# A change to a kernel

A Trainium2 kernel in raw Bass. Each change is traced through the code before it is run; then its result is given, and at the end why.

## The inputs

From the reference program:

~~~python
D_MODEL = 1024
BATCH = 1
SEQ = 256
DEPTH = 2
HEAD_DIM = 64
N_HEADS = D_MODEL // HEAD_DIM
MIX_WIDTH = N_HEADS * HEAD_DIM
H_FOX = 5
H_MOBA = 5
H_DIL = N_HEADS - H_FOX - H_MOBA
ROT_DIM = HEAD_DIM // 4
ROPE_THETA = 500000.0
Q_BLOCK = 128
FORGET_BIAS_INIT = 3.0
MOBA_BLOCK = 256
MOBA_TOPK = 3
MOBA_Q_CHUNK = 16
DIL_PATTERNS = ((128, 1), (512, 4), (2048, 16))
BAND_BLOCK = 128
D_FF = 3584
N_EXPERTS = 8
TOP_K = 2
MOE_ROW_BLOCK = 256
EPS = 1e-6
kernel_name = "hymba_fox_moba_dilated_moe"
_drawn_inputs = setup_inputs
def setup_inputs(seed: int = 0) -> dict:
    key = jax.random.key(seed)
    ks = iter(jax.random.split(key, 64))
    def nrm(shape, scale):
        return jax.random.normal(next(ks), shape, jnp.float32) * scale
    def gain(n):
        return 1.0 + nrm((n,), 0.02)
    inp = {"x": nrm((BATCH, SEQ, D_MODEL), 1.0)}
    for l in range(DEPTH):
        p = "l%d_" % l
        inp[p + "norm_mix"] = gain(D_MODEL)
        inp[p + "w_in"] = nrm((D_MODEL, 3 * MIX_WIDTH + H_FOX), D_MODEL ** -0.5)
        inp[p + "b_f"] = FORGET_BIAS_INIT + nrm((H_FOX,), 0.5)
        inp[p + "mix_gain"] = gain(MIX_WIDTH)
        inp[p + "w_out"] = nrm((MIX_WIDTH, D_MODEL), MIX_WIDTH ** -0.5)
        inp[p + "norm_ffn"] = gain(D_MODEL)
        if l % 2 == 0:
            inp[p + "w1"] = nrm((D_MODEL, D_FF), D_MODEL ** -0.5)
            inp[p + "w3"] = nrm((D_MODEL, D_FF), D_MODEL ** -0.5)
            inp[p + "w2"] = nrm((D_FF, D_MODEL), D_FF ** -0.5)
        else:
            inp[p + "w_router"] = nrm((D_MODEL, N_EXPERTS), D_MODEL ** -0.5)
            inp[p + "we1"] = nrm((N_EXPERTS, D_MODEL, D_FF), D_MODEL ** -0.5)
            inp[p + "we3"] = nrm((N_EXPERTS, D_MODEL, D_FF), D_MODEL ** -0.5)
            inp[p + "we2"] = nrm((N_EXPERTS, D_FF, D_MODEL), D_FF ** -0.5)
    inp["final_norm"] = gain(D_MODEL)
    return inp
def setup_inputs(seed=0):
    import zlib
    import numpy as np
    out = dict(_drawn_inputs(seed))
    spreads = {}
    factors = {'l1_norm_mix': 2.827, 'l1_norm_ffn': 2.845, 'final_norm': 2.986}
    for name, (base, spread) in spreads.items():
        noise = np.random.default_rng([zlib.crc32(name.encode()), seed]).standard_normal(out[name].shape)
        drawn = base * np.exp(spread * noise) if base else spread * noise
        out[name] = __import__('jax').numpy.asarray(drawn.astype(out[name].dtype))
    for name, factor in factors.items():
        out[name] = (out[name] * factor).astype(out[name].dtype)
    return out
~~~

## The kernel

This version passes the check below. Parts that the changes do not touch are left out, as marked.

~~~python
import concourse.bass as bass
from concourse import mybir
from contextlib import ExitStack
F32 = mybir.dt.float32
F32R = mybir.dt.float32r
I32 = mybir.dt.int32
U32 = mybir.dt.uint32
ALU = mybir.AluOpType
ACT = mybir.ActivationFunctionType
AX = mybir.AxisListType.X
P = 128
D = 1024
S = 256
HD = 64
NH = 16
H_FOX = 5
H_MOBA = 5
F = 3584
NE = 8
EPS = 1e-6
TT = S // P
KD = D // P
# ... lines 23 to 25 left out
GROUP = WIDE
# ... lines 27 to 36 left out
CAP = P
SCATTER_BANKS = (1, 3, 4, 5)
SCATTER, SPREAD = 3, 21
TRI = 3 * P
GROUPS = ((0, H_FOX * HD), (H_FOX * HD, (H_FOX + H_MOBA) * HD), ((H_FOX + H_MOBA) * HD, D))
C_ID, C_LT, C_ONE, C_IOTA = 0, 128, 256, 384
C_CAUSAL, C_UNION, C_MULT = 512, 512 + TRI, 512 + 2 * TRI
C_COS = 512 + 3 * TRI
C_SIN = C_COS + TT * HALF
C_SEL = C_SIN + TT * HALF
C_END = C_SEL + H_FOX * P
# ... lines 48 to 54 stand in the diff
         16: [("scores", 6), ("probs", 5), ("values", 4)], 17: [("scores", 7), ("probs", 6), ("values", 5)],
         18: [("turn", 2), ("probs", 7), ("values", 6)], 19: [("scores", 8), ("values", 7)],
         20: [("scores", 9), ("probs", 8)], 21: [("scores", 10), ("probs", 9), ("values", 8)],
         22: [("scores", 11), ("probs", 10), ("values", 9)], 23: [("probs", 11), ("values", 10)],
# ... lines 59 to 70 left out
        for half in range(2):
# ... lines 72 to 75 left out
def hybrid_trunk(nc, a, out):
    ctx = ExitStack()
    with ctx:
        def sb(name, shape, dt=F32):
            return ctx.enter_context(nc.sbuf_tensor(name, shape, dt))
        def sem(name):
            return ctx.enter_context(nc.semaphore(name))
# ... lines 83 to 88 left out
        hT_hi = sb("hT_hi", [P, KD, S], F32R)
        hT_lo = sb("hT_lo", [P, KD, S], F32R)
        gain = sb("gain", [P, D])
        work = sb("work", [P, TT * 3 * D + 2 * KD * S])
        hid = sb("hid", [P, TT, GROUP])
# ... lines 94 to 97 left out
        bf = sb("b_forget", [H_FOX, 1])
        wr = sb("w_router", [P, KD, NE])
        rope_t1 = sb("rope_t1", [P, 4 * HB * HALF])
        wf_cut = sb("w_forget_cut", [P, KD, 2, H_FOX], F32R)
        wr_cut = sb("w_router_cut", [P, KD, 2, NE], F32R)
        small = sb("small", [P, 320])
        idx8 = sb("idx8", [P, TT, 8], U32)
        counts = sb("counts", [1, 16], I32)
        ident = const[:, C_ID:C_ID + P]
        before = const[:, C_LT:C_LT + P]
        ones = const[:, C_ONE:C_ONE + P]
# ... lines 109 to 113 left out
        probs = hid[:, :, 0:TRI]
# ... lines 115 to 121 left out
        y_sb = work[:, o:o + D]
        hg_hi = hT_hi[:, :, 0:CAP]
        hg_lo = hT_lo[:, :, 0:CAP]
# ... lines 125 to 130 stand in the diff
        rinv = small[:, 112:144].rearrange("p (t h) -> p t h", t=TT)
        cT = small[:, 144:144 + TT * H_FOX].rearrange("p (t h) -> p t h", t=TT)
        lg = small[:, 160:176].rearrange("p (t e) -> p t e", t=TT)
        top = small[:, 176:192].rearrange("p (t e) -> p t e", t=TT)
# ... lines 135 to 140 left out
        dz = small[:, 288:290]
# ... lines 142 to 147 left out
        fox = early[0:H_FOX, 0:2 * S].rearrange("h (r t) -> h r t", r=2)
        rope_t = (h[:, :, :].rearrange("p t d -> p (t d)")[:, H_FOX * TRI:H_FOX * TRI + 4 * HB * HALF],
                  rope_t1[:, :])
        bank = [ctx.enter_context(nc.psum_tensor(f"bank{i}", [P, 512], F32)) for i in range(8)]
        const_in, x_in, small_in = sem("const_in"), sem("x_in"), sem("small_in")
        wf_in = sem("wf_in")
        gain_in = sem("gain_in")
        tile_in = [sem(f"tile_in{i}") for i in range(RAW_SLOTS)]
# ... lines 156 to 162 stand in the diff
                                                            sem("wr_hi_done"), sem("wr_cut_done"))
        forget_done, forget_ln, c_ready = sem("forget_done"), sem("forget_ln"), sem("c_ready")
        proj_by_act, proj_by_dve = sem("proj_by_act"), sem("proj_by_dve")
        bias_done, bias_ready = sem("bias_done"), sem("bias_ready")
        rope_by_dve, rope_by_pool = sem("rope_by_dve"), sem("rope_by_pool")
        pool_chain = sem("pool_chain")
        qk_tr_done, qkT_by_act, qkT_by_dve = sem("qk_tr_done"), sem("qkT_by_act"), sem("qkT_by_dve")
        scores_done, logits_ready, exp_done, weighted = (sem("scores_done"), sem("logits_ready"),
                                                         sem("exp_done"), sem("weighted"))
        probs_tr_done, probsT_ready, pv_done, o_ready = (sem("probs_tr_done"), sem("probsT_ready"),
                                                         sem("pv_done"), sem("o_ready"))
        silu_done, hid_done = sem("silu_done"), sem("hid_done")
        hid_tr_done, hidT_hi_done, hidT_done = sem("hid_tr_done"), sem("hidT_hi_done"), sem("hidT_done")
        router_done, top_ready, z_ready, mask_ready = (sem("router_done"), sem("top_ready"),
                                                       sem("z_ready"), sem("mask_ready"))
        pos_done, counts_ready = sem("pos_done"), sem("counts_ready")
        pick_ready = sem("pick_ready")
        gather_done, hg_hi_done, hg_ready = sem("gather_done"), sem("hg_hi_done"), sem("hg_ready")
        scatter_done, scatter_added = sem("scatter_done"), sem("scatter_added")
        gated_ready, spread_done, spread_ready = sem("gated_ready"), sem("spread_done"), sem("spread_ready")
        y_copied = sem("y_copied")
        out_ready, out_stored = sem("out_ready"), sem("out_stored")
        act_chain = sem("act_chain")
        dve_chain, dve_chain_pass, dve_chain_end = sem("dve_chain"), sem("dve_chain_pass"), sem("dve_chain_end")
        def linker(eng, s):
            n = [0]
            def link(ins):
                n[0] += 1
                ins.then_inc(s, 1)
                eng.wait_ge(s, n[0])
            return link
        MIX0 = (0, MIX_TILES + PER_FFN)
        FFN0 = (MIX_TILES, 2 * MIX_TILES + PER_FFN)
        silu_before_cut = {2 * (up_tile(g) + 2) + CUT_SLOTS - 1: g for g in range(NG)}
        mult_before_cut = {2 * (up_tile(g) + 4) + CUT_SLOTS - 1: g for g in range(NG)}
# ... lines 198 to 203 stand in the diff
            n = m // 2
            return raw[:, n % RAW_SLOTS, (m % 2) * HALF_TILE:(m % 2 + 1) * HALF_TILE]
        split_tiles = [n0 + 2 * beta + half for n0 in MIX0 for beta, (kind, _) in enumerate(BLOCKS) if kind == "qk"
# ... lines 207 to 209 left out
        def cut_hi(act, m, trip=0):
# ... lines 211 to 214 left out
            act.copy(w_hi[:, m % CUT_SLOTS, :], raw_half(m)).then_inc(hi_done, 1)
        def cut_lo(dve, m, trip=0):
            dve.wait_ge(hi_done, m + 1 + per_trip(trip, 2 * PER_FFN))
            dve.tensor_tensor(w_lo[:, m % CUT_SLOTS, :], raw_half(m), w_hi[:, m % CUT_SLOTS, :].bitcast(F32),
                              ALU.subtract).then_inc(cut_done, 1)
        def block_out(beta, t):
            kind, b = BLOCKS[beta]
            if kind == "v":
                return qkv[:, t, 2 * D + b * WIDE:2 * D + (b + 1) * WIDE], bank[t][:, :]
            return (qkv[:, t, 0:2 * D].rearrange("p (s n) -> p s n", s=2)[:, :, b * HB * HD:(b + 1) * HB * HD],
                    bank[t][:, :].rearrange("p (s n) -> p s n", s=2))
# ... lines 226 to 244 left out
        def _(sp):
# ... lines 246 to 301 left out
            for t in range(TT):
                sp.wait_ge(out_ready, t + 1)
# ... lines 304 to 306 left out
        def _(pool):
# ... lines 308 to 311 left out
            for i, name in enumerate(order):
# ... lines 313 to 315 left out
                if i in (1, 4):
                    if i == 1:
                        pool.wait_ge(const_in, 16)
                    for beta, (kind, b) in enumerate(BLOCKS):
                        if kind == "qk" and b:
                            pool.wait_ge(proj_by_dve, 6 * (i // 3) + beta + 1)
                            rotate(pool, link, b, 1, rope_by_pool)
        @block.scalar
        def _(act):
            link = linker(act, act_chain)
# ... lines 326 to 346 stand in the diff
                    act.wait_ge(small_in, 16)
# ... lines 348 to 358 stand in the diff
                        lo, hi = (0, P) if t == 0 else (P, TRI)
                        row = probs[:, hh % 2, lo:hi]
                        ins = act.activation(row, row, ACT.Exp, bias=negmax[:, hh, t:t + 1],
                                             accum_out=rowsum[:, t, hh:hh + 1])
                    ins.then_inc(exp_done, 1)
                def copy_probsT(hh):
# ... lines 365 to 367 left out
                    act.copy(probsT[:, hh % 2, :], bank[4 + hh % 2][:, 0:TRI]).then_inc(probsT_ready, 1)
                for s in range(max(STEPS) + 1):
# ... lines 370 to 377 stand in the diff
                                       ACT.Copy, scale=HD ** -0.5).then_inc(qkT_by_act, 1)
                    for hh in steps(s, "probs"):
# ... lines 380 to 386 stand in the diff
            def silu(g, trip, tokens):
# ... lines 388 to 402 stand in the diff
                if m in silu_before_cut:
# ... lines 404 to 413 stand in the diff
                for half in range(2):
                    act.wait_ge(gather_done, per_trip(trip, 2) + half + 1)
                    act.copy(hg_hi[:, half * 4:half * 4 + 4, :], bank[4 + half][:, :].rearrange("p (k c) -> p k c", k=4)
                             ).then_inc(hg_hi_done, 1)
            def expert(pass_no, e, last):
# ... lines 419 to 429 left out
                for half in range(2):
                    act.copy(y_sb[:, half * 512:(half + 1) * 512], bank[6 + half][:, :]).then_inc(y_copied, 1)
# ... lines 432 to 442 left out
            act.wait_ge(counts_ready, 1)
            most = act.value_load(counts[0:1, NE:NE + 1], min_val=0, max_val=S)
# ... lines 445 to 501 stand in the diff
                        for t in range(TT):
                            lo, hi = (0, P) if t == 0 else (P, TRI)
                            link(dve.scalar_tensor_tensor(out=fox_bias[:, hh, lo:hi], in0=src[:, 0:hi - lo],
# ... lines 505 to 507 left out
                def logits(hh):
# ... lines 509 to 511 left out
                    if hh < H_FOX:
                        bias = fox_bias[:, hh, :]
                    else:
                        c0 = C_CAUSAL if hh < H_FOX + H_MOBA else C_UNION
                        bias = const[:, c0:c0 + TRI]
                    for t in range(TT):
                        lo, hi = (0, P) if t == 0 else (P, TRI)
                        ins = dve.tensor_tensor_reduce(out=probs[:, hh % 2, lo:hi], in0=bank[2 + hh % 2][:, lo:hi],
# ... lines 520 to 524 left out
                def weight(hh):
                    dve.wait_ge(exp_done, NH * layer + hh + 1)
                    for t in range(TT):
                        lo, hi = (0, P) if t == 0 else (P, TRI)
                        row = probs[:, hh % 2, lo:hi]
                        ins = dve.tensor_tensor_reduce(out=row, in0=row, in1=const[:, C_MULT + lo:C_MULT + hi],
                                                       scale=1.0, scalar=0.0, op0=ALU.mult, op1=ALU.add,
                                                       accum_out=rowsum[:, t, hh:hh + 1])
                        if t == 0:
                            link(ins)
                    ins.then_inc(weighted, 1)
                def divide(q4):
                    dve.wait_ge(pv_done, NH * layer + 4 * q4 + 4)
                    link(dve.reciprocal(rinv[:, :, 4 * q4:4 * q4 + 4], rowsum[:, :, 4 * q4:4 * q4 + 4]))
                    src = bank[6 + q4 % 2][:, :].rearrange("p (t h d) -> p t h d", t=TT, h=4)
# ... lines 540 to 545 left out
                for s in range(max(STEPS) + 1):
                    for hh in steps(s, "probs"):
# ... lines 548 to 556 left out
                    if s % 4 == 0 and 0 < s <= PROJ_HALVES:
                        kind, b = BLOCKS[s // 4 - 1]
                        if kind == "qk" and b:
                            dve.wait_ge(proj_by_act, 6 * layer + s // 4)
# ... lines 561 to 567 stand in the diff
                                        bank[3][:, :].rearrange("p (c t) -> p c t", c=2)).then_inc(qkT_by_dve, 1)
                    for hh in steps(s, "scores"):
                        logits(hh)
# ... lines 571 to 575 left out
                for t in range(TT):
                    for i, (lo, hi) in enumerate(GROUPS):
                        link(dve.tensor_tensor_reduce(out=h[:, t, lo:hi], in0=o_tok[:, t, lo:hi],
# ... lines 579 to 585 stand in the diff
                        ins = dve.scalar_tensor_tensor(out=h[:, t, lo:hi], in0=o_tok[:, t, lo:hi],
                                                       scalar=rstd[:, 3 * t + i:3 * t + i + 1], in1=gm[:, lo:hi],
                                                       op0=ALU.mult, op1=ALU.mult)
                        if i < 2:
                            link(ins)
                    ins.then_inc(y_ready, 1)
                copy_transposed(3 * layer + 1)
                cut_lo(dve, 2 * n0 + 31)
                for half in range(2):
                    dve.wait_ge(half_used, 2 * (n0 + 12 + 2 * half + 2))
# ... lines 596 to 601 stand in the diff
            def hidden(g, trip, tokens):
                n = FFN0[0 if tokens == TT else 1]
                count = TT * g if tokens == TT else TT * NG + g
# ... lines 605 to 611 stand in the diff
                    dve.tensor_tensor(hidT_lo[:, t, :], bank[2 + t][:, :], hidT_hi[:, t, :].bitcast(F32), ALU.subtract
                                      ).then_inc(hidT_done, 1)
# ... lines 614 to 621 stand in the diff
                if m in mult_before_cut:
                    hidden(mult_before_cut[m], 0, TT)
                cut_lo(dve, 2 * FFN0[0] + m)
            dve.wait_ge(half_used, 2 * (FFN0[0] + PER_FFN))
            for t in range(TT):
# ... lines 627 to 635 stand in the diff
            by_part = bank[4][:, 0:TT * 2 * NE].rearrange("p (t u e) -> p t u e", t=TT, u=2)
            link(dve.tensor_copy(lg, by_part[:, :, 0, :]))
            link(dve.tensor_tensor(lg, lg, by_part[:, :, 1, :], ALU.add))
            for t in range(TT):
# ... lines 640 to 646 stand in the diff
            dve.tensor_tensor(mask, pick0, pick1, ALU.add).then_inc(mask_ready, 1)
            dve.wait_ge(mask_ready, 1)
            dve.wait_ge(z_ready, 1)
# ... lines 650 to 663 left out
            def experts(pass_no, link):
# ... lines 665 to 689 left out
                def expert(e, last):
                    trip = moe_trip(pass_no, e)
                    i = e + (NE + 1) * pass_no
                    for m in range(CUT_SLOTS, 2 * PER_FFN + CUT_SLOTS):
# ... lines 694 to 701 left out
                        if m == 2 * SPREAD - CUT_SLOTS:
                            for t in range(TT):
                                dve.tensor_scalar(
                                    gated[:, t, :], pick[:, bass.ds(e, 1), t, :].rearrange("p e c -> p (e c)"),
                                    gate[:, t, bass.ds(e, 1)], None, ALU.mult).then_inc(gated_ready, 1)
                        if m == 2 * (SPREAD + 1) + CUT_SLOTS:
                            dve.wait_ge(spread_done, trip + 1)
                            dve.tensor_copy(spread, bank[1][:, 0:S]).then_inc(spread_ready, 1)
# ... lines 710 to 717 left out
            dve.wait_ge(scatter_added, 4 * (NE + 1))
            most = dve.value_load(counts[0:1, NE:NE + 1], min_val=0, max_val=S)
            with dve.If(most > CAP):
# ... lines 721 to 727 stand in the diff
                for t in range(TT):
# ... lines 729 to 735 stand in the diff
                pe.wait_ge(hT_done, 4 * stage + 4)
            def await_cut(m, trip=0):
                pe.wait_ge(cut_done, m + 1 + per_trip(trip, 2 * PER_FFN))
# ... lines 739 to 743 left out
            def half_product(m, kk0, a_hi, a_lo, banks, trip=0):
                await_cut(m, trip)
                for t in range(len(banks)):
                    for k in range(KT // 2):
                        kk = kk0 + k
                        ins = product(banks[t][:, :], a_hi[:, kk, t * P:(t + 1) * P],
                                      a_lo[:, kk, t * P:(t + 1) * P], m, slice(k * WIDE, (k + 1) * WIDE),
                                      kk == 0, kk == KD - 1)
                ins.then_inc(half_used, 1)
# ... lines 753 to 755 left out
            def project(n0, c, banks):
                for half in range(2):
                    d_product(n0 + 2 * c + half, half, hT_hi, hT_lo, banks)
# ... lines 759 to 772 stand in the diff
                        pe.transpose(bank[4][:, t * H_FOX:(t + 1) * H_FOX], fox[:, 0, t * P:(t + 1) * P],
                                     ident[0:H_FOX, 0:H_FOX])
                    for hh in range(H_FOX):
                        ins = pe.matmul(bank[5 + hh // 2][:, (hh % 2) * S:(hh % 2 + 1) * S],
                                        const[0:H_FOX, C_SEL + hh * P:C_SEL + (hh + 1) * P], fox[:, 1, :],
                                        start=True, stop=True)
                    ins.then_inc(bias_done, 1)
                def turn(b):
# ... lines 781 to 784 left out
                    for which in range(2):
                        for cc in range(2):
                            for t in range(TT):
                                c0 = which * D + (2 * b + cc) * P
                                ins = pe.transpose(bank[2 + which][:, cc * S + t * P:cc * S + (t + 1) * P],
                                                   qkv[:, t, c0:c0 + P], ident)
                        ins.then_inc(qk_tr_done, 1)
                def scores(hh):
# ... lines 793 to 802 left out
                def transpose_probs(hh):
# ... lines 804 to 807 left out
                    else:
                        pe.wait_ge(weighted, (NH - H_FOX - H_MOBA) * layer + hh - H_FOX - H_MOBA + 1)
                    if hh >= 2:
                        pe.wait_ge(probsT_ready, NH * layer + hh - 1)
                    for blk in range(3):
                        ins = pe.transpose(bank[4 + hh % 2][:, blk * P:(blk + 1) * P],
                                           probs[:, hh % 2, blk * P:(blk + 1) * P], ident)
                    ins.then_inc(probs_tr_done, 1)
                def values(hh):
# ... lines 817 to 822 left out
                    c0 = (hh % 4) * HD
# ... lines 824 to 828 left out
                for s in range(max(STEPS) + 1):
                    if s % 4 == 0 and 0 < s <= PROJ_HALVES:
# ... lines 831 to 839 stand in the diff
                        elif kind == "scores":
                            scores(i)
                        elif kind == "probs":
# ... lines 843 to 846 left out
                await_hT(3 * layer + 1)
                for half in range(2):
                    project(n0 + 12, half, [bank[2 * half + t] for t in range(TT)])
            def swiglu(n0, trip, tokens, a_hi, a_lo, y_banks, behind):
                count = 0 if tokens == TT else TT * NG
                def transpose_hid(g):
                    for t in range(tokens):
                        pe.wait_ge(hid_done, count + tokens * g + t + 1 + per_trip(trip, NG))
                        for c in range(CH):
                            ins = pe.transpose(bank[2 + t][:, c * P:(c + 1) * P], hid[:, t, c * P:(c + 1) * P], ident)
                        ins.then_inc(hid_tr_done, 1)
                for j, (kind, g, half) in enumerate(ffn_order()):
                    n = n0 + j
                    if kind == "w1" and half == 0 and g:
                        pe.wait_ge(silu_done, count + tokens * g + per_trip(trip, NG))
                    if kind == "w3" and half == 0 and g:
                        pe.wait_ge(hidT_done, count + tokens * g + per_trip(trip, NG))
# ... lines 864 to 888 left out
            await_hT(2)
# ... lines 890 to 892 left out
            await_hT(5)
            pe.wait_ge(wr_cut_done, 1)
            for t in range(TT):
                for k in range(KD):
                    for part in (hT_hi, hT_lo):
                        ins = pe.matmul(bank[4][:, t * 2 * NE:(t + 1) * 2 * NE], part[:, k, t * P:(t + 1) * P],
                                        wr_cut[:, k, :, :].rearrange("p u e -> p (u e)"),
                                        start=(k == 0 and part is hT_hi), stop=(k == KD - 1 and part is hT_lo))
            ins.then_inc(router_done, 1)
            pe.wait_ge(mask_ready, 1)
            pe.matmul(bank[5][:, 0:NE], before, mask[:, 0, :], start=True, stop=True)
            pe.matmul(bank[5][:, NE:2 * NE], ones, mask[:, 0, :], start=True, stop=False)
# ... lines 905 to 910 stand in the diff
                        for t in range(TT):
                            rows = pick[:, bass.ds(e, 1), t, :].rearrange("p e c -> p (e c)")
                            kk = half * 4 + k
                            ins = pe.matmul(bank[4 + half][:, k * CAP:(k + 1) * CAP], h[:, t, kk * P:(kk + 1) * P],
                                            rows, start=(t == 0), stop=(t == TT - 1))
                    ins.then_inc(gather_done, 1)
# ... lines 917 to 923 left out
            def expert(pass_no, e, last):
# ... lines 925 to 927 left out
                def spread_gates():
                    pe.wait_ge(gated_ready, per_trip(trip, 2) + 2)
                    pe.wait_ge(scatter_added, 4 * i + 4)
                    for t in range(TT):
                        ins = pe.transpose(bank[1][:, t * P:(t + 1) * P], gated[:, t, :], ident)
                    ins.then_inc(spread_done, 1)
# ... lines 934 to 995 left out
~~~

## The check

Each version is built for the chip and then run in the instruction-level simulator with its race detector on. The run must end, and the outputs must be finite and agree with the reference within bounds. A version can fail by a data race, a semaphore race, a deadlock, NaN or inf, wrong values, a read of memory that it has not written, or a refusal by the build. The simulator fills memory that was never written with NaN and refuses most reads of bytes that still belong to an earlier tile.

## Change 1, to the kernel above

~~~diff
--- before.py
+++ after.py
@@ -48,7 +48,7 @@
 BLOCKS = (("qk", 0), ("v", 0), ("qk", 1), ("qk", 2), ("v", 1), ("qk", 3))
 PROJ_HALVES = 4 * len(BLOCKS)
 HB = 4
-STEPS = {3: [("bias", 0)], 5: [("turn", 0)], 6: [("scores", 0)], 7: [("scores", 1), ("probs", 0)],
+STEPS = {0: [("forget", 0)], 1: [("turn_forget", 0)], 3: [("bias", 0)], 5: [("turn", 0)], 6: [("scores", 0)], 7: [("scores", 1), ("probs", 0)],
          8: [("scores", 2), ("probs", 1), ("values", 0)], 9: [("scores", 3), ("probs", 2), ("values", 1)],
          10: [("probs", 3), ("values", 2)], 11: [("values", 3)],
          13: [("turn", 1)], 14: [("scores", 4)], 15: [("scores", 5), ("probs", 4)],
@@ -125,6 +125,9 @@
         ss = small[:, 0:8]
         rstd = small[:, 8:16]
         newton = small[:, 306:314]
+        rstd_x = small[:, 314:316]
+        square = hid[:, :, :].rearrange("p t n -> p (t n)")
+        forget_tok = small[:, 256:256 + TT * H_FOX].rearrange("p (t h) -> p t h", t=TT)
         negmax = small[:, 16:48].rearrange("p (h t) -> p h t", t=TT)
         rowmax = small[:, 48:80].rearrange("p (h t) -> p h t", t=TT)
         rowsum = small[:, 80:112].rearrange("p (t h) -> p t h", t=TT)
@@ -156,7 +159,9 @@
         hi_done, cut_done, half_used = sem("hi_done"), sem("cut_done"), sem("half_used")
         h_ready = sem("h_ready")
         y_ready = sem("y_ready")
-        var_ready, root_ready = sem("var_ready"), sem("root_ready")
+        var_ready, root_ready, rstd_ready = sem("var_ready"), sem("root_ready"), sem("rstd_ready")
+        h_scaled = sem("h_scaled")
+        forget_tok_done, forget_tok_ready = sem("forget_tok_done"), sem("forget_tok_ready")
         tr_done = sem("tr_done")
         hT_hi_done, hT_done = sem("hT_hi_done"), sem("hT_done")
         wf_hi_done, wf_cut_done, wr_hi_done, wr_cut_done = (sem("wf_hi_done"), sem("wf_cut_done"),
@@ -198,6 +203,8 @@
         hid_before_cut = {2 * (up_tile(g + 1) + 1 if g + 1 < NG else down_tile(g)) + CUT_SLOTS: g for g in range(NG)}
         def per_trip(trip, step):
             return 0 if isinstance(trip, int) and trip == 0 else trip * step
+        def turned(stage, b):
+            return bank[(4, 5, 2, 3)[b] if stage % 3 == 0 else 4 + b]
         def halves(n):
             return (2 * n, 2 * n + 1)
         def raw_half(m):
@@ -326,21 +333,21 @@
             def copy_transposed(stage):
                 for b in range(4):
                     act.wait_ge(tr_done, 4 * stage + b + 1)
-                    act.copy(hT_hi[:, 2 * b:2 * b + 2, :], bank[4 + b][:, :].rearrange("p (k t) -> p k t", k=2)
+                    act.copy(hT_hi[:, 2 * b:2 * b + 2, :], turned(stage, b)[:, :].rearrange("p (k t) -> p k t", k=2)
                              ).then_inc(hT_hi_done, 1)
-            def root(norm_no, n):
+            def root(norm_no, r):
                 act.wait_ge(var_ready, norm_no + 1)
-                link(act.activation(rstd[:, 0:n], ss[:, 0:n], ACT.Ln))
-                act.activation(rstd[:, 0:n], rstd[:, 0:n], ACT.Exp, scale=-0.5).then_inc(root_ready, 1)
+                link(act.activation(r, ss[:, 0:r.shape[1]], ACT.Ln))
+                act.activation(r, r, ACT.Exp, scale=-0.5).then_inc(root_ready, 1)
             def mixer(layer):
                 n0 = MIX0[layer]
                 act.wait_ge(wf_in, 32 * (layer + 1))
                 act.copy(wf_cut[:, :, 0, :], wf[:, :, :]).then_inc(wf_hi_done, 1)
-                root(3 * layer, TT)
                 if not layer:
                     for m in halves(0):
                         cut_hi(act, m)
                 copy_transposed(3 * layer)
+                root(3 * layer, rstd_x)
                 if not layer:
                     for m in halves(1):
                         cut_hi(act, m)
@@ -348,11 +355,12 @@
                     act.copy(wr_cut[:, :, 0, :], wr[:, :, :]).then_inc(wr_hi_done, 1)
                 for s in range(4, CUT_SLOTS):
                     cut_hi(act, 2 * n0 + s)
-                act.wait_ge(forget_done, layer + 1)
-                link(act.activation(fox[:, 0, :], bank[4][0:H_FOX, 0:S], ACT.Identity, bias=bf[:, :]))
-                link(act.activation(fox[:, 1, :], fox[:, 0, :], ACT.Abs))
-                link(act.activation(fox[:, 1, :], fox[:, 1, :], ACT.Exp, scale=-1.0))
-                act.activation(fox[:, 1, :], fox[:, 1, :], ACT.Ln, bias=1.0).then_inc(forget_ln, 1)
+                def forget_logarithm():
+                    act.wait_ge(forget_done, layer + 1)
+                    link(act.activation(fox[:, 0, :], bank[4][0:H_FOX, 0:S], ACT.Identity, bias=bf[:, :]))
+                    link(act.activation(fox[:, 1, :], fox[:, 0, :], ACT.Abs))
+                    link(act.activation(fox[:, 1, :], fox[:, 1, :], ACT.Exp, scale=-1.0))
+                    act.activation(fox[:, 1, :], fox[:, 1, :], ACT.Ln, bias=1.0).then_inc(forget_ln, 1)
                 def exps(hh):
                     act.wait_ge(logits_ready, NH * layer + hh + 1)
                     for t in range(TT):
@@ -370,8 +378,12 @@
                     if s < PROJ_HALVES:
                         if s % 4 == 3:
                             act.wait_ge(half_used, 2 * n0 + s + 1)
-                            act.copy(*block_out(s // 4, 0)).then_inc(proj_by_act, 1)
+                            act.wait_ge(rstd_ready, 3 * layer + 1)
+                            act.activation(*block_out(s // 4, 0), ACT.Copy, scale=rstd_x[:, 0:1]
+                                           ).then_inc(proj_by_act, 1)
                         cut_hi(act, 2 * n0 + s + CUT_SLOTS)
+                    if s == 1:
+                        forget_logarithm()
                     for b in steps(s, "turn"):
                         act.wait_ge(qk_tr_done, 2 * (4 * layer + b) + 1)
                         act.activation(qkT[:, 2 * b:2 * b + 2, :], bank[2][:, :].rearrange("p (c t) -> p c t", c=2),
@@ -380,7 +392,7 @@
                         copy_probsT(hh)
                     for hh in steps(s, "scores"):
                         exps(hh)
-                root(3 * layer + 1, 3 * TT)
+                root(3 * layer + 1, rstd[:, 0:3 * TT])
                 copy_transposed(3 * layer + 1)
                 for m in halves(n0 + 15)[1:] + halves(FFN0[layer]) + halves(FFN0[layer] + 1):
                     cut_hi(act, m)
@@ -388,15 +400,17 @@
                 n = FFN0[0 if tokens == TT else 1]
                 act.wait_ge(half_used, 2 * (n + up_tile(g) + 2) + per_trip(trip, 2 * PER_FFN))
                 for t in range(tokens):
-                    act.activation(hid[:, t, :], bank[t][:, :], ACT.Silu).then_inc(silu_done, 1)
+                    scale = rstd_x[:, t:t + 1] if tokens == TT else 1.0
+                    act.activation(hid[:, t, :], bank[t][:, :], ACT.Silu, scale=scale).then_inc(silu_done, 1)
             def hid_hi(count, trip, tokens):
                 for t in range(tokens):
                     act.wait_ge(hid_tr_done, count + t + 1 + per_trip(trip, NG))
                     act.copy(hidT_hi[:, t, :], bank[2 + t][:, :]).then_inc(hidT_hi_done, 1)
             mixer(0)
             n0 = FFN0[0]
-            root(2, TT)
             copy_transposed(2)
+            root(2, rstd_x)
+            act.wait_ge(rstd_ready, 3)
             for m in range(4, 2 * PER_FFN + 4):
                 if m in hid_before_cut:
                     hid_hi(TT * hid_before_cut[m], 0, TT)
@@ -404,10 +418,13 @@
                     silu(silu_before_cut[m], 0, TT)
                 cut_hi(act, 2 * n0 + m)
             mixer(1)
-            root(5, TT)
             copy_transposed(5)
+            root(5, rstd_x)
             for m in range(4, CUT_SLOTS):
                 cut_hi(act, 2 * FFN0[1] + m)
+            act.wait_ge(rstd_ready, 6)
+            for t in range(TT):
+                act.activation(h[:, t, :], h[:, t, :], ACT.Copy, scale=rstd_x[:, t:t + 1]).then_inc(h_scaled, 1)
             act.wait_ge(top_ready, 1)
             act.activation(z, dz, ACT.Exp).then_inc(z_ready, 1)
             def gathered_hi(trip):
@@ -445,57 +462,79 @@
             with act.If(most > CAP):
                 experts(1)
                 act.nop()
-            root(6, TT)
+            root(6, rstd_x)
         @block.vector
         def _(dve):
             link = linker(dve, dve_chain)
             def await_gain(i):
                 dve.wait_ge(gain_in, 16 * (i + 1))
                 return gain[:, :]
-            def inverse_root(norm_no, n, link):
+            def variance(norm_no, n):
                 dve.tensor_scalar(ss[:, 0:n], ss[:, 0:n], EPS, None, ALU.add).then_inc(var_ready, 1)
+            def inverse_root(norm_no, r, link):
+                n = r.shape[1]
                 dve.wait_ge(root_ready, norm_no + 1)
-                link(dve.tensor_tensor(newton[:, 0:n], rstd[:, 0:n], rstd[:, 0:n], ALU.mult))
+                link(dve.tensor_tensor(newton[:, 0:n], r, r, ALU.mult))
                 link(dve.tensor_tensor(newton[:, 0:n], newton[:, 0:n], ss[:, 0:n], ALU.mult))
                 link(dve.tensor_scalar(newton[:, 0:n], newton[:, 0:n], -0.5, 1.5, ALU.mult, ALU.add))
-                link(dve.tensor_tensor(rstd[:, 0:n], rstd[:, 0:n], newton[:, 0:n], ALU.mult))
-            def norm(gain_no, done, link):
+                dve.tensor_tensor(r, r, newton[:, 0:n], ALU.mult).then_inc(rstd_ready, 1)
+                dve.wait_ge(rstd_ready, norm_no + 1)
+            def sum_squares(t, link):
+                link(dve.tensor_tensor_reduce(out=square, in0=x[:, t, :], in1=x[:, t, :], scale=1.0 / D, scalar=0.0,
+                                              op0=ALU.mult, op1=ALU.add, accum_out=ss[:, t:t + 1]))
+            def gained(gain_no, t):
+                dve.tensor_tensor(h[:, t, :], x[:, t, :], await_gain(gain_no), ALU.mult).then_inc(h_ready, 1)
+            def norm_products(norm_no):
+                sum_squares(0, link)
+                copy_transposed(norm_no)
+                sum_squares(1, link)
+                variance(norm_no, TT)
+                inverse_root(norm_no, rstd_x, link)
+            def final_norm(link):
                 for t in range(TT):
-                    link(dve.tensor_tensor_reduce(out=h[:, t, :], in0=x[:, t, :], in1=x[:, t, :], scale=1.0 / D, scalar=0.0,
-                                                  op0=ALU.mult, op1=ALU.add, accum_out=ss[:, t:t + 1]))
-                inverse_root(gain_no, TT, link)
-                g = await_gain(gain_no)
+                    sum_squares(t, link)
+                variance(6, TT)
+                inverse_root(6, rstd_x, link)
+                g = await_gain(6)
                 for t in range(TT):
-                    dve.scalar_tensor_tensor(out=h[:, t, :], in0=x[:, t, :], scalar=rstd[:, t:t + 1], in1=g,
-                                             op0=ALU.mult, op1=ALU.mult).then_inc(done, 1)
+                    dve.scalar_tensor_tensor(out=h[:, t, :], in0=x[:, t, :], scalar=rstd_x[:, t:t + 1], in1=g,
+                                             op0=ALU.mult, op1=ALU.mult).then_inc(out_ready, 1)
             def copy_transposed(stage):
                 for b in range(4):
                     dve.wait_ge(hT_hi_done, 4 * stage + b + 1)
-                    dve.tensor_tensor(hT_lo[:, 2 * b:2 * b + 2, :], bank[4 + b][:, :].rearrange("p (k t) -> p k t", k=2),
+                    dve.tensor_tensor(hT_lo[:, 2 * b:2 * b + 2, :], turned(stage, b)[:, :].rearrange("p (k t) -> p k t", k=2),
                                       hT_hi[:, 2 * b:2 * b + 2, :].bitcast(F32), ALU.subtract).then_inc(hT_done, 1)
             def mixer(layer):
                 n0 = MIX0[layer]
-                norm(3 * layer, h_ready, link)
+                if not layer:
+                    for t in range(TT):
+                        gained(0, t)
+                    norm_products(0)
                 dve.wait_ge(wf_hi_done, layer + 1)
                 dve.tensor_tensor(wf_cut[:, :, 1, :], wf[:, :, :], wf_cut[:, :, 0, :].bitcast(F32), ALU.subtract
                                   ).then_inc(wf_cut_done, 1)
                 if not layer:
-                    for m in halves(0):
-                        cut_lo(dve, m)
-                copy_transposed(3 * layer)
-                if not layer:
-                    for m in halves(1):
+                    for m in halves(0) + halves(1):
                         cut_lo(dve, m)
                     dve.wait_ge(wr_hi_done, 1)
                     dve.tensor_tensor(wr_cut[:, :, 1, :], wr[:, :, :], wr_cut[:, :, 0, :].bitcast(F32), ALU.subtract
                                       ).then_inc(wr_cut_done, 1)
                 for s in range(4, CUT_SLOTS):
                     cut_lo(dve, 2 * n0 + s)
-                dve.wait_ge(forget_ln, layer + 1)
-                link(dve.tensor_scalar(fox[:, 0, :], fox[:, 0, :], 0.0, None, ALU.min))
-                link(dve.tensor_tensor(fox[:, 1, :], fox[:, 0, :], fox[:, 1, :], ALU.subtract))
-                link(dve.tensor_tensor_scan(fox[:, 0, :], ones[0:H_FOX, 0:1].to_broadcast([H_FOX, S]), fox[:, 1, :], 0.0, ALU.mult, ALU.add))
-                dve.tensor_scalar(fox[:, 1, :], fox[:, 0, :], -1.0, None, ALU.mult).then_inc(c_ready, 1)
+                def forget_logits():
+                    dve.wait_ge(forget_tok_done, layer + 1)
+                    parts = bank[5][:, 0:TT * 2 * H_FOX].rearrange("p (t u h) -> p t u h", t=TT, u=2)
+                    link(dve.tensor_copy(forget_tok, parts[:, :, 0, :]))
+                    link(dve.tensor_tensor(forget_tok, forget_tok, parts[:, :, 1, :], ALU.add))
+                    dve.tensor_tensor(forget_tok, forget_tok, rstd_x.unsqueeze(2).to_broadcast([P, TT, H_FOX]),
+                                      ALU.mult).then_inc(forget_tok_ready, 1)
+                def cumulate():
+                    dve.wait_ge(forget_ln, layer + 1)
+                    link(dve.tensor_scalar(fox[:, 0, :], fox[:, 0, :], 0.0, None, ALU.min))
+                    link(dve.tensor_tensor(fox[:, 1, :], fox[:, 0, :], fox[:, 1, :], ALU.subtract))
+                    link(dve.tensor_tensor_scan(fox[:, 0, :], ones[0:H_FOX, 0:1].to_broadcast([H_FOX, S]),
+                                                fox[:, 1, :], 0.0, ALU.mult, ALU.add))
+                    dve.tensor_scalar(fox[:, 1, :], fox[:, 0, :], -1.0, None, ALU.mult).then_inc(c_ready, 1)
                 def fox_biases(heads):
                     for hh in heads:
                         src = bank[5 + hh // 2][:, (hh % 2) * S:(hh % 2 + 1) * S]
@@ -561,7 +600,12 @@
                             rotate(dve, link, b, 0, rope_by_dve)
                     if s < PROJ_HALVES and s % 4 == 3:
                         dve.wait_ge(half_used, 2 * n0 + s + 1)
-                        dve.tensor_copy(*block_out(s // 4, 1)).then_inc(proj_by_dve, 1)
+                        dst, src = block_out(s // 4, 1)
+                        dve.tensor_scalar(dst, src, rstd_x[:, 1:2], None, ALU.mult).then_inc(proj_by_dve, 1)
+                    if s == 0:
+                        forget_logits()
+                    if s == 2:
+                        cumulate()
                     for b in steps(s, "turn"):
                         dve.wait_ge(qk_tr_done, 2 * (4 * layer + b) + 2)
                         dve.tensor_copy(qkT[:, KD + 2 * b:KD + 2 * b + 2, :],
@@ -579,7 +623,8 @@
                                                       in1=o_tok[:, t, lo:hi], scale=1.0 / (hi - lo), scalar=0.0,
                                                       op0=ALU.mult, op1=ALU.add,
                                                       accum_out=ss[:, 3 * t + i:3 * t + i + 1]))
-                inverse_root(3 * layer + 1, 6, link)
+                variance(3 * layer + 1, 3 * TT)
+                inverse_root(3 * layer + 1, rstd[:, 0:3 * TT], link)
                 gm = await_gain(3 * layer + 1)
                 for t in range(TT):
                     for i, (lo, hi) in enumerate(GROUPS):
@@ -596,6 +641,8 @@
                     for t in range(TT):
                         xs = x[:, t, half * 512:(half + 1) * 512]
                         link(dve.tensor_tensor(xs, xs, bank[2 * half + t][:, :], ALU.add))
+                        if half:
+                            gained(3 * layer + 2, t)
                     if half == 0:
                         for m in halves(FFN0[layer]) + halves(FFN0[layer] + 1):
                             cut_lo(dve, m)
@@ -605,7 +652,11 @@
                 dve.wait_ge(half_used, 2 * (n + up_tile(g) + 4) + per_trip(trip, 2 * PER_FFN))
                 for t in range(tokens):
                     dve.wait_ge(silu_done, count + t + 1 + per_trip(trip, NG))
-                    dve.tensor_tensor(hid[:, t, :], hid[:, t, :], bank[2 + t][:, :], ALU.mult).then_inc(hid_done, 1)
+                    if tokens == TT:
+                        dve.scalar_tensor_tensor(out=hid[:, t, :], in0=bank[2 + t][:, :], scalar=rstd_x[:, t:t + 1],
+                                                 in1=hid[:, t, :], op0=ALU.mult, op1=ALU.mult).then_inc(hid_done, 1)
+                    else:
+                        dve.tensor_tensor(hid[:, t, :], hid[:, t, :], bank[2 + t][:, :], ALU.mult).then_inc(hid_done, 1)
             def hid_lo(count, trip, tokens):
                 for t in range(tokens):
                     dve.wait_ge(hidT_hi_done, count + t + 1 + per_trip(trip, NG))
@@ -614,8 +665,7 @@
             dve.wait_ge(x_in, 16)
             dve.wait_ge(const_in, 16)
             mixer(0)
-            norm(2, h_ready, link)
-            copy_transposed(2)
+            norm_products(2)
             for m in range(4, 2 * PER_FFN + 4):
                 if m in hid_before_cut:
                     hid_lo(TT * hid_before_cut[m], 0, TT)
@@ -627,9 +677,10 @@
                 for half in range(2):
                     xs = x[:, t, half * 512:(half + 1) * 512]
                     link(dve.tensor_tensor(xs, xs, bank[4 + 2 * t + half][:, :], ALU.add))
+                gained(3, t)
+            norm_products(3)
             mixer(1)
-            norm(5, h_ready, link)
-            copy_transposed(5)
+            norm_products(5)
             for m in range(4, CUT_SLOTS):
                 cut_lo(dve, 2 * FFN0[1] + m)
             dve.wait_ge(router_done, 1)
@@ -640,7 +691,8 @@
                 link(dve.max(top[:, t, :], lg[:, t, :]))
                 link(dve.max_index(idx8[:, t, :], top[:, t, :], lg[:, t, :]))
             link(dve.tensor_copy(idf, idx8[:, :, :]))
-            dve.tensor_tensor(dz, top[:, :, 1], top[:, :, 0], ALU.subtract).then_inc(top_ready, 1)
+            link(dve.tensor_tensor(dz, top[:, :, 1], top[:, :, 0], ALU.subtract))
+            dve.tensor_tensor(dz, dz, rstd_x, ALU.mult).then_inc(top_ready, 1)
             for t in range(TT):
                 link(dve.tensor_scalar(pick0[:, t, :], iota[:, 0:NE], idf[:, t, 0:1], None, ALU.is_equal))
                 link(dve.tensor_scalar(pick1[:, t, :], iota[:, 0:NE], idf[:, t, 1:2], None, ALU.is_equal))
@@ -721,7 +773,7 @@
                 experts(1, linker(dve, dve_chain_pass))
                 dve.wait_ge(scatter_added, 8 * (NE + 1))
                 dve.nop()
-            norm(6, out_ready, linker(dve, dve_chain_end))
+            final_norm(linker(dve, dve_chain_end))
         @block.tensor
         def _(pe):
             def transpose_tokens(stage, ready, value):
@@ -729,7 +781,7 @@
                     pe.wait_ge(ready, value + t + 1)
                     for k in range(KD):
                         c0 = (k % 2) * S + t * P
-                        ins = pe.transpose(bank[4 + k // 2][:, c0:c0 + P], h[:, t, k * P:(k + 1) * P], ident)
+                        ins = pe.transpose(turned(stage, k // 2)[:, c0:c0 + P], h[:, t, k * P:(k + 1) * P], ident)
                         if t == TT - 1 and k % 2 == 1:
                             ins.then_inc(tr_done, 1)
             def await_hT(stage):
@@ -759,14 +811,22 @@
             def mixer(layer):
                 n0 = MIX0[layer]
                 transpose_tokens(3 * layer, h_ready, 4 * layer)
-                await_hT(3 * layer)
-                pe.wait_ge(wf_cut_done, layer + 1)
-                for k in range(KD):
-                    for w_part, part in ((0, hT_hi), (1, hT_hi), (0, hT_lo)):
-                        ins = pe.matmul(bank[4][0:H_FOX, 0:S], wf_cut[:, k, w_part, :], part[:, k, :],
-                                        start=(k == 0 and w_part == 0 and part is hT_hi),
-                                        stop=(k == KD - 1 and part is hT_lo))
-                ins.then_inc(forget_done, 1)
+                def forget():
+                    pe.wait_ge(wf_cut_done, layer + 1)
+                    await_hT(3 * layer)
+                    for t in range(TT):
+                        for k in range(KD):
+                            for part in (hT_hi, hT_lo):
+                                ins = pe.matmul(bank[5][:, t * 2 * H_FOX:(t + 1) * 2 * H_FOX],
+                                                part[:, k, t * P:(t + 1) * P],
+                                                wf_cut[:, k, :, :].rearrange("p u h -> p (u h)"),
+                                                start=(k == 0 and part is hT_hi), stop=(k == KD - 1 and part is hT_lo))
+                    ins.then_inc(forget_tok_done, 1)
+                def turn_forget():
+                    pe.wait_ge(forget_tok_ready, layer + 1)
+                    for t in range(TT):
+                        ins = pe.transpose(bank[4][0:H_FOX, t * P:(t + 1) * P], forget_tok[:, t, :], ident)
+                    ins.then_inc(forget_done, 1)
                 def bias():
                     pe.wait_ge(c_ready, layer + 1)
                     for t in range(TT):
@@ -831,9 +891,15 @@
                         pe.wait_ge(proj_by_act, 6 * layer + s // 4)
                         pe.wait_ge(proj_by_dve, 6 * layer + s // 4)
                     if s < PROJ_HALVES:
+                        if s < 4:
+                            pe.wait_ge(hT_done, 4 * 3 * layer + s + 1)
                         half_product(2 * n0 + s, (s % 4) * (KT // 2), hT_hi, hT_lo, [bank[t] for t in range(TT)])
                     for kind, i in STEPS.get(s, ()):
-                        if kind == "bias":
+                        if kind == "forget":
+                            forget()
+                        elif kind == "turn_forget":
+                            turn_forget()
+                        elif kind == "bias":
                             bias()
                         elif kind == "turn":
                             turn(i)
@@ -905,6 +971,7 @@
             pe.matmul(bank[5][:, NE:2 * NE], before, mask[:, 1, :], start=False, stop=True)
             pe.matmul(bank[6][0:1, 0:NE], ones[:, 0:1], mask[:, 0, :], start=True, stop=False)
             pe.matmul(bank[6][0:1, 0:NE], ones[:, 0:1], mask[:, 1, :], start=False, stop=True).then_inc(pos_done, 1)
+            pe.wait_ge(h_scaled, TT)
             def gather(e):
                 for half in range(2):
                     for k in range(4):
~~~

### Trace

1. Inventory, in diff order.
- STEPS gains `0: forget` and `1: turn_forget`.
- New views: `rstd_x` = small 314:316, `square` = all of `hid`, `forget_tok` = small 256:266.
- New semaphores: `rstd_ready`, `h_scaled`, `forget_tok_done`, `forget_tok_ready`.
- `turned()` puts stages 0 and 3 in banks 4,5,2,3, other stages in 4..7.
- ACT: `root` takes a view and at stages 0, 2, 3 and 5 follows `copy_transposed`; the forget logarithm moves to s=1; projection copies and FFN0 Silu take scale `rstd_x`; `h` is scaled in place before the experts.
- DVE: the norm is split into `gained`, `sum_squares`, `variance`, `inverse_root`; forget work moves to s=0 and s=2; projections, `hidden` and `dz` take `rstd_x`.
- PE: transposes use `turned`; forget products are token-major in bank 5 and turned into bank 4; the first four half products wait per block; gather waits `h_scaled`.

2. Do `h_ready` counts still match? `gained` increments once per t, for norms 0, 2, 3, 5: totals 2, 4, 6, 8. PE waits `4 * layer + t + 1`, so 1,2 in mixer 0 and 5,6 in mixer 1. The order of norms is unchanged. Stage 2 and 5 calls and the gain loads are left out, but each gain's last read still carries the `h_ready`, `y_ready` or `out_ready` increment it had. `gained(2,t)` runs after gain 1's reads and waits `gain_in` 48. Counts agree.

3. Stage 3, the early start. DVE at t=0 adds banks 4 and 5 into x, links both, then `gained(3, 0)`. PE may then write `turned(3, ·)` = banks 4,5,2,3 while DVE at t=1 reads banks 6 and 7. Is any bank shared? Banks 4,5 have been read; 6,7 are untouched. Banks 2,3 held w3 products and turned hidden rows, consumed before `hidT_done`, which the final down products needed, and DVE waited `half_used` for all of FFN0. No collision: the altered bank list is what closes this.

4. Stages 2 and 5. At half=1 DVE reads banks 2 and 3, and `gained` for t=0 lets PE write banks 4..7 while DVE reads bank 3. These are different banks. Was `h` still being read as y? The wait on `half_used` for `2 * (n0 + 12 + 2 * half + 2)` comes after stage 1's transposes in PE order, and matmuls complete in program order. x at t is complete, since both halves' adds are linked before `gained`.

5. Per-block waits. PE waits `4*3*layer + s + 1`: layer 0 gives 1..4, layer 1 gives 13..16. Half product s takes kk from `(s % 4) * (KT // 2)`; four halves cover KD=8, so kk = 2s, 2s+1. Block b of hT holds exactly 2b, 2b+1, and DVE's hT_lo increment follows ACT's hT_hi. At s=3 the count is full, so s≥4 is covered.

6. Forget path. Banks 4 and 5 held transposes; `await_hT` guards bank 5 before the first matmul, so both readers are finished. Shapes: lhsT [128,128], rhs [128,10], output columns t*10..t*10+10. Start is set only at k=0 with hT_hi. The t=1 start clears the bank's bits, but group t=0 has ended, and cleared bits leave data intact, as the Trainium skill's PSUM page says. `parts` splits (t u h) = 2·2·5 correctly; the copy and the add each take one PSUM input. The product with `rstd_x` is linked behind the add. The transposes of [128,5] give [5,128] in bank 4, then ACT adds `bf` after scaling. That is the right formula.

7. Do the step waits close a cycle? PE s=0: half product, forget. DVE s=0: `forget_logits` needs only that. PE s=1: half product, then `turn_forget` needs DVE s=0. ACT s=1 needs PE s=1. DVE s=2 `cumulate` needs ACT s=1. PE s=3 bias needs DVE s=2. Cuts at s=2 need ACT `cut_hi`, which needs PE half product 2, before bias. DVE's cut line is left out; placed either way within a step it depends, through ACT's `cut_hi`, on half product s and otherwise on work of earlier steps. At norm 0, DVE waits hT_hi_done, ACT reaches it after cuts 0 and 1, then `root` waits `var_ready`, which DVE sends after `sum_squares(1)`. No cycle.

8. `fox` lifetime: its write moves from before the loop to s=1, its last PE read stays in bias at s=3. `early` is defined in left-out lines, but the new interval lies inside the old one. `wf_cut` is rewritten in layer 1 only after ACT waited `forget_done` 1, and forget products precede that on PE.

9. `square` = `hid`, 2·GROUP columns; `hid[:, t, :]` pairs with whole 512-wide banks, so 1024 = D. Earlier users of `hid`: norms 2 and 5 follow `half_used`, past all probability transposes; norm 3 follows all of FFN0; norm 6 follows `scatter_added`, which the last expert's products precede. Later ACT writers: FFN0 Silu is behind `act.wait_ge(rstd_ready, 3)`, expert Silu behind 6, and exps behind `logits_ready`. The two squares are linked with each other.

10. `rstd_x`: does ACT rewrite it while DVE still reads? Norm 2's root waits `var_ready` 3; DVE's projection reads were signalled by `proj_by_dve`, which PE awaited before later half products. FFN0's reads precede `hid_done`, consumed by PE before the `half_used` DVE waits on. Norms increment `rstd_ready` to 1..7; waits 1, 4 in mixers and 3, 6 elsewhere match norms 0, 3, 2, 5. `rstd` for the group norms is separate. `ss` is rewritten only after `root_ready`.

11. small 256:266 and 314:316: part of the layout is left out. `newton` ends at 314 and `small` has 320 columns. Router temporaries near 256 would be written after mixer(1), when `forget_tok` is dead; that no other view covers these columns is not shown.

12. Router and experts. Unscaled `lg` keeps the order, as rstd is positive; `dz` is linked, then multiplied, so `z` sees the true difference. ACT scales `h` after `tr_done` 24, so stage 5 transposes are finished; gather waits `h_scaled` 2. Expert Silu has scale 1.0 and hidden is unscaled, since gathered rows are scaled already. FFN0 computes Silu(r·a)·(r·b), correct.

13. Operand legality. ScalarE scale may be a per-partition pointer, by the Trainium skill's ScalarE page. DVE `scalar_tensor_tensor` has one PSUM tensor and one SBUF tensor. `unsqueeze` on a view is new in the printed lines; nothing shows it refused. F32R with 10 output columns resembles the router's 16.

14. Weighing. No fault was met. The riskiest new access is PE's stage 3 transpose of token tile 0 during DVE's adds for tile 1; `(4, 5, 2, 3)[b] if stage % 3 == 0` keeps the banks apart. Residual doubt lies in hidden overlaps of `small` and builder acceptance. The forecast is a pass.

Verdict before the run: it passes the check (chance of passing: 84 in 100).

### Result

The version passed the check.

## Why change 1 passed

A near version failed with a data race:

~~~text
PsumBankConflict: PSUM bank conflict (core 0): PE WRITE(bank6) and the earlier DVE READ(bank6) both use PSUM bank 6, partitions 0-31, and nothing orders them: the earlier instruction is DVE instruction #377 and engine PE is only synchronized with DVE instructions through #376.
Prior Instruction I-4010 : DVE TensorTensor out=[dt.float32@x_res_set+1024:[[2048, 128], [1, 512]]] in=[dt.float32@x_res_set+1024:[[2048, 128], [1, 512]], dt.float32@bank6_set:[[512, 128], [1, 512]]] op=AluOpType.add  update:S[dve_chain]++1
[cut]
~~~

From that version to this one:

~~~diff
--- before.py
+++ after.py
@@ -204,4 +204,6 @@
         def per_trip(trip, step):
             return 0 if isinstance(trip, int) and trip == 0 else trip * step
+        def turned(stage, b):
+            return bank[(4, 5, 2, 3)[b] if stage % 3 == 0 else 4 + b]
         def halves(n):
             return (2 * n, 2 * n + 1)
@@ -332,5 +334,5 @@
                 for b in range(4):
                     act.wait_ge(tr_done, 4 * stage + b + 1)
-                    act.copy(hT_hi[:, 2 * b:2 * b + 2, :], bank[4 + b][:, :].rearrange("p (k t) -> p k t", k=2)
+                    act.copy(hT_hi[:, 2 * b:2 * b + 2, :], turned(stage, b)[:, :].rearrange("p (k t) -> p k t", k=2)
                              ).then_inc(hT_hi_done, 1)
             def root(norm_no, r):
@@ -501,5 +503,5 @@
                 for b in range(4):
                     dve.wait_ge(hT_hi_done, 4 * stage + b + 1)
-                    dve.tensor_tensor(hT_lo[:, 2 * b:2 * b + 2, :], bank[4 + b][:, :].rearrange("p (k t) -> p k t", k=2),
+                    dve.tensor_tensor(hT_lo[:, 2 * b:2 * b + 2, :], turned(stage, b)[:, :].rearrange("p (k t) -> p k t", k=2),
                                       hT_hi[:, 2 * b:2 * b + 2, :].bitcast(F32), ALU.subtract).then_inc(hT_done, 1)
             def mixer(layer):
@@ -780,5 +782,5 @@
                     for k in range(KD):
                         c0 = (k % 2) * S + t * P
-                        ins = pe.transpose(bank[4 + k // 2][:, c0:c0 + P], h[:, t, k * P:(k + 1) * P], ident)
+                        ins = pe.transpose(turned(stage, k // 2)[:, c0:c0 + P], h[:, t, k * P:(k + 1) * P], ident)
                         if t == TT - 1 and k % 2 == 1:
                             ins.then_inc(tr_done, 1)
~~~

The place most easily broken is the start of stage 3. After the dense feed-forward, DVE adds token tile 0 from banks 4 and 5, then runs `gained(3, t)`, which increments `h_ready`. That lets PE begin `transpose_tokens(3 * layer, ...)` while DVE still reads banks 6 and 7 for tile 1 through `bank[4 + 2 * t + half]`.

The near version transposed into `bank[4 + k // 2]`, so k = 4 and 5 wrote bank 6, and k = 6 and 7 bank 7. Its message names that pair: a PE write and the earlier DVE `TensorTensor` add, `in=` bank 6 and the x slice at +1024, with PE synchronized only through #376. The add's own increment is on `dve_chain`, which PE is not shown to wait on.

In this version `bank[(4, 5, 2, 3)[b] if stage % 3 == 0 else 4 + b]` sends stage 3 to banks 4, 5, 2, 3. DVE has finished 4 and 5 before the increment, because those adds are linked, and 6 and 7 are not touched. Stages 2 and 5 keep banks 4 to 7, since their late adds read `bank[2 * half + t]`, banks 2 and 3 at half 1. The rule, that two engines on one bank and quadrant need an order, is stated by the message and by the Trainium skill's PSUM page.

The trace in hindsight. The forecast was right. Step 3 decided it, with the same bank list that the near version's diff adds; step 4 explains why stages 2 and 5 may keep banks 4 to 7.

Step 9 holds: its "expert Silu behind 6" refers to `act.wait_ge(rstd_ready, 6)`, which ACT passes before the experts.

Recounted: `h_ready` totals 2, 4, 6, 8; hT waits 1 to 4 and 13 to 16; `rstd_ready` ends at 7; forget columns 0 to 20.

Step 11 rested on left-out layout lines of `small`, step 8 on the left-out definition of `early`, step 7 on a left-out cut line, step 13 on the builder's acceptance of `unsqueeze`. The pass settles these for the simulator and the build; a chip was not run.

To carry over. When a change signals one token tile ready before the next tile's PSUM reads are done, list the banks that the released PE writes can reach and the banks still being read, for each stage separately.
